# A change to a kernel

A Trainium2 kernel in raw Bass. Each change is traced through the code before it is run; then its result is given, and at the end why.

## The inputs

From the reference program:

~~~python
D_MODEL = 1024
BATCH = 1
SEQ = 512
DEPTH = 1
CHUNK = 64
N_MEM = 256
MIX_WIDTH = D_MODEL
M_WIDTH = MIX_WIDTH // 2
M_HEADS = 4
M_HDIM = M_WIDTH // M_HEADS
M_CONV = 4
F_BIAS_LO = 3.0
F_BIAS_HI = 6.0
R_WIDTH = MIX_WIDTH - M_WIDTH
R_HDIM = 64
R_HEADS = R_WIDTH // R_HDIM
R_DECAY_LORA = 64
R_AAA_LORA = 64
R_GATE_LORA = 160
DECAY_SCALE = math.exp(-0.5)
X_HEADS = 4
X_HDIM = D_MODEL // X_HEADS
D_FF = 2816
FFN_CONV = 3
NORM_EPS = 1e-6
GN_EPS = 64e-5
M_COLS = 4 * M_WIDTH + 2 * M_HEADS
R_COLS = 3 * R_WIDTH + R_DECAY_LORA + R_AAA_LORA + R_GATE_LORA
IN_COLS = M_COLS + R_COLS
MEM_LEN = 256
ROPE_THETA = 500000.0
EPS = 1e-6
NEG = -1e30
Q_BLOCK = 128
N_BRANCH = 3
BRANCH_WIDTH = 512
A_HEADS = 8
A_HEAD_DIM = 64
A_ROT = A_HEAD_DIM // 4
IDX_HEADS = 8
IDX_DIM = 64
IDX_ROT = IDX_DIM // 4
TOPK_MAX = 256
B_HEADS = 8
B_NOPE = 64
B_ROPE = 32
B_VDIM = 64
B_QK = B_NOPE + B_ROPE
B_Q_RANK = 384
B_KV_RANK = 256
M_HEAD_DIM = 128
_drawn_inputs = setup_inputs
def setup_inputs(seed=0):
    out = dict(first_inputs(seed))
    for name, value in second_inputs(seed + 1).items():
        if name != "x":
            out[name + "_2"] = value
    return out
def setup_inputs(seed=0):
    import zlib
    import numpy as np
    out = dict(_drawn_inputs(seed))
    spreads = {}
    factors = {'norm_mix': 2.811,
     'm_conv_b': 7.819,
     'm_norm_g': 6.73,
     'r_a0': 3.293,
     'r_kk': 8.0,
     'r_gn_g': 7.506,
     'r_gn_b': 6.72,
     'norm_x': 8.0,
     'norm_mem': 8.0,
     'norm_ffn': 3.866,
     'f_conv_b': 5.644,
     'norm_final': 2.756,
     'g_norm_2': 7.951,
     'g_qn_a_2': 8.0,
     'g_kn_a_2': 8.0,
     'g_cq_2': 8.0,
     'g_ckv_2': 8.0,
     'g_qn_b_2': 8.0,
     'g_kn_b_2': 8.0,
     'g_mem_2': 8.0,
     'g_qn_m_2': 8.0,
     'g_kn_m_2': 8.0}
    for name, (base, spread) in spreads.items():
        noise = np.random.default_rng([zlib.crc32(name.encode()), seed]).standard_normal(out[name].shape)
        drawn = base * np.exp(spread * noise) if base else spread * noise
        out[name] = __import__('jax').numpy.asarray(drawn.astype(out[name].dtype))
    for name, factor in factors.items():
        out[name] = (out[name] * factor).astype(out[name].dtype)
    return out
~~~

## The kernel

This version passes the check below. Parts that the changes do not touch are left out, as marked.

~~~python
import math
from collections import namedtuple
from contextlib import ExitStack, contextmanager
import numpy as np
import concourse.bass as bass
from concourse import mybir
F32 = mybir.dt.float32
F32R = mybir.dt.float32r
I32 = mybir.dt.int32
ALU = mybir.AluOpType
ACT = mybir.ActivationFunctionType
AX = mybir.AxisListType.X
P = 128
S = 512
D = 1024
DT = D // P
ST = S // P
MEM = 256
# ... lines 19 to 22 left out
MW, MH, MHD = 512, 4, 128
RW, RH, RHD = 512, 8, 64
CH = 64
NCH = S // CH
PAIRS = RW // P
LORA_G = 160
CHOOSE_STEPS = 8
GATES = 3
# ... lines 31 to 36 left out
AH, AHD, AROT = 8, 64, 16
BH, BNOPE, BROPE, BV, BQK = 8, 64, 32, 64, 96
MAX_ROWS = 2 * BH
# ... lines 40 to 46 left out
SLOTS = 4
PARTS = 4
LEAD = PARTS - 1
def feature_tile(mat, col, cols=P, rows=D, row=0):
    return [b for r in range(0, rows, P) for b in padded([(mat, row + r, min(P, rows - r), col, cols)])]
def padded(blocks, before=0):
# ... lines 53 to 92 left out
            plan.append(("gate", feature_tile(w2, C_GATE + n * D + m * P)))
# ... lines 94 to 127 left out
    cols = []
    def put(name, vec, size=P, start=0):
        vec = np.asarray(vec).reshape(-1)
# ... lines 131 to 169 left out
    cols = np.arange(2 * MAX_ROWS)[None, :]
# ... lines 171 to 203 left out
    def inc(self):
        self.total += 1
        return self.sem, 1
    def ge(self, n):
        return self.sem, self.base + n
    def all(self):
        return self.sem, self.base + self.total
class Kernel:
    def __init__(self, nc, ctx):
        self.nc, self.ctx, self.counters, self.names = nc, ctx, {}, 0
# ... lines 214 to 226 left out
    def sbuf(self, ctx, name, shape, dt=F32, high=False):
# ... lines 228 to 249 left out
    def const(self, name, rows=P):
        at, n = self.const_at[name]
        return self.consts[0:rows, at:at + n]
    def vec(self, name, tile=0, rows=P):
        c = VECTORS[name] + tile
        return self.vecs[0:rows, c:c + 1]
# ... lines 256 to 288 left out
    def small_load(self):
        return self.small_landed, self.small
    def tile_ready(self, t):
        return self.low_ready, t + 1
class Halves:
    def __init__(self, hi, lo):
        self.hi, self.lo = hi, lo
    def __getitem__(self, at):
        return Halves(self.hi[at], self.lo[at])
def halves(k, ctx, name, shape, high=False):
# ... lines 299 to 311 left out
    def emit(k, pe, t0, bank, arriving=None):
# ... lines 313 to 325 left out
    def __init__(self, name, emit, engine, take, tiles=1, then=None):
        self.name, self.emit, self.engine, self.take, self.tiles, self.then = name, emit, engine, take, tiles, then
def project(k, jobs, arriving=None, before=None, after=None, banks=8, beside=None, beside_at=None, first_act=None):
    taken = {"act": k.counter("bank_taken_act"), "dve": k.counter("bank_taken_dve")}
# ... lines 330 to 408 left out
        self.taken = k.taken_in_background
# ... lines 410 to 435 left out
    def act(self, act, steps):
        for at in range(self.act_at, min(self.act_at + steps, DT * len(self.jobs))):
            i, kt = divmod(at, DT)
            if kt == 0:
                if i:
                    self.take(act, i - 1)
                self.k.split_high(act, self.tile(i) + 1 + LEAD)
            self.act_at = at + 1
# ... lines 444 to 469 left out
    def act(self, act, steps):
        pass
def project_tokens(k, name, x, tokens, take, ktiles=DT, width=512, before=None):
    nt = tokens // P
# ... lines 474 to 476 left out
    out_taken = k.counter("bank_taken_act")
# ... lines 478 to 504 left out
class Norms:
    def __init__(self, k, ctx, groups, n=S, per=1, room=None, landed=None, tag="", names=(), kept=None, sum_bank=0, mean_bank=None, turn_bank=4, wides=None, turn_banks=None):
        self.sum_bank, self.turn_bank, self.turn_banks = sum_bank, turn_bank, turn_banks or wides or 3
# ... lines 508 to 510 left out
        nt = n // P
        self.landed = landed
        self.k, self.groups, self.n, self.per, self.nt = k, groups, n, per, nt
        self.tiles = [(g, first, last) + tile for g, (size, members) in enumerate(groups)
                      for first, last, tile in [(m == 0, m == len(members) - 1, t) for m, t in enumerate(members)]]
# ... lines 516 to 518 left out
        if room is None:
            room = k.sbuf(ctx, k.fresh("norm_room"), [P, 7, n])
        self.multi = len(groups[0][1]) > 1
        self.W = 2 if room.shape[1] >= 6 else 1
        added = self.W + (len(groups) if self.multi else 0)
# ... lines 524 to 526 left out
        self.wide = room[:, 0:self.W].rearrange("p g (j m) -> p g j m", m=P)
        self.added, self.sq, self.whole = room[:, self.W:], room[:, added:], room[:, self.W:]
        self.sums = None if self.multi else room[0:len(groups) * per, 6, :]
        self.squares, uses, done = [], 0, {"square_act": 0, "square_pool": 0}
        for i, (g, first, last, src, dst, rows, gain) in enumerate(self.tiles):
            name = "square_pool" if self.by_pool[i] else "square_act"
            done[name] += 1
            if self.multi and first:
                self.squares.append((self.added[0:rows, g, :], None, name, done[name]))
# ... lines 536 to 541 stand in the diff
        G = self.named
        return G("norm_low").ge((i + 1) // 2) if i % 2 else G("low_dve").ge(i // 2 + 1)
    def all_ready(self, pe):
        for i in range(max(0, len(self.tiles) - 2), len(self.tiles)):
            pe.wait_ge(*self.ready(i))
    def act(self, act, beside=None):
        self.act_squares(act, beside)
        self.act_roots(act)
        if not self.k.split_h:
            self.k.split_high(act, 1)
        self.act_parts(act)
    def act_squares(self, act, beside=None, begin=0, end=MAX_ROWS):
        k, nc, G, n, nt, per, tiles = self.k, self.k.nc, self.named, self.n, self.nt, self.per, self.tiles
        for i, (g, first, last, src, dst, rows, gain) in enumerate(tiles):
            if begin <= i < end and not self.by_pool[i]:
                square, use = self.squares[i][0:2]
                if use is not None and use >= self.R:
                    act.wait_ge(*G("added" if self.multi else "sums_ready").ge(use - self.R + 1))
                if self.landed:
                    act.wait_ge(*self.landed(i))
                nc.scalar.activation(square, src, ACT.Square).then_inc(*G("square_act").inc())
        if beside:
            beside.act(act)
    def act_roots(self, act):
        self.act_root(act)
        self.act_wide(act, 0, len(self.groups) - self.plain)
    def act_root(self, act):
        k, nc, G, n, nt, per, tiles = self.k, self.k.nc, self.named, self.n, self.nt, self.per, self.tiles
        act.wait_ge(*G("mean_ready" if self.multi else "means_turned").ge(1))
        cols = len(self.groups) * per
        means = self.st[:] if self.multi else k.banks[self.mean_bank][:, 0:nt * cols].rearrange("p (j c) -> p j c", c=cols)
        nc.scalar.activation(self.st[:], means, ACT.Sqrt).then_inc(*G("root_ready").inc())
    def act_wide(self, act, begin, end):
        k, nc, G, n, nt, per, tiles = self.k, self.k.nc, self.named, self.n, self.nt, self.per, self.tiles
        for g in range(self.plain + begin, self.plain + end):
            rows, m = self.groups[g][1][0][2], g - self.plain
            act.wait_ge(*G("rstd_ready").ge(1))
            if m >= self.W:
                act.wait_ge(*G("turned_ready").ge(m - self.W + 1))
            for h in range(per):
                last = nc.scalar.copy(self.wide[:, m % self.W, :, h * RHD:(h + 1) * RHD] if per == 2 else self.wide[:, m % self.W, :, 0:rows],
                                      self.st[:, :, g * per + h:g * per + h + 1].to_broadcast([P, nt, RHD if per == 2 else rows]))
            last.then_inc(*G("wide_ready").inc())
    def act_parts(self, act):
        k, nc, G, n, nt, per, tiles = self.k, self.k.nc, self.named, self.n, self.nt, self.per, self.tiles
# ... lines 587 to 595 left out
    def pool_squares(self, pool):
        k, nc, G, n, nt, per, tiles = self.k, self.k.nc, self.named, self.n, self.nt, self.per, self.tiles
        for i, (g, first, last, src, dst, rows, gain) in enumerate(tiles):
            if self.by_pool[i]:
                square, use = self.squares[i][0:2]
                if use is not None and use >= self.R:
                    pool.wait_ge(*G("added" if self.multi else "sums_ready").ge(use - self.R + 1))
                if self.landed:
                    pool.wait_ge(*self.landed(i))
                nc.gpsimd.tensor_tensor(square, src, src, ALU.mult).then_inc(*G("square_pool").inc())
    def pool_parts(self, pool):
        k, nc, G, n, nt, per, tiles = self.k, self.k.nc, self.named, self.n, self.nt, self.per, self.tiles
# ... lines 608 to 617 left out
    def pe_sums(self, pe):
        k, nc, G, n, nt, per, tiles = self.k, self.k.nc, self.named, self.n, self.nt, self.per, self.tiles
# ... lines 620 to 623 left out
        for i, (g, first, last, src, dst, rows, gain) in enumerate(tiles):
# ... lines 625 to 636 left out
                                 square, start=(i == 0), stop=(i == len(tiles) - 1)).then_inc(*G("sums_ready").inc())
# ... lines 638 to 643 left out
        k, nc, G = self.k, self.k.nc, self.named
# ... lines 645 to 651 left out
    def pe_turns(self, pe, begin=0, end=MAX_ROWS):
        k, nc, G, n, nt, per, tiles = self.k, self.k.nc, self.named, self.n, self.nt, self.per, self.tiles
        for g in range(self.plain + begin, min(self.plain + end, len(self.groups))):
            rows, m = self.groups[g][1][0][2], g - self.plain
            pe.wait_ge(*G("wide_ready").ge(m + 1))
            if m >= self.turn_banks:
                pe.wait_ge(*G("normed").ge(m - self.turn_banks + 1))
            for j in range(nt):
                mm = nc.tensor.transpose(k.banks[self.turn_bank + m % self.turn_banks][0:rows, j * P:(j + 1) * P], self.wide[:, m % self.W, j, 0:rows],
                                         k.const("ident"))
            mm.then_inc(*G("turned_ready").inc())
# ... lines 663 to 668 left out
    def dve_adds(self, dve):
        k, nc, G, n, nt, per, tiles = self.k, self.k.nc, self.named, self.n, self.nt, self.per, self.tiles
        if self.landed:
            dve.wait_ge(*self.landed(None))
        if self.multi:
            for i, (g, first, last, src, dst, rows, gain) in enumerate(tiles):
                if not first:
                    square, use, name, count = self.squares[i]
                    dve.wait_ge(*G(name).ge(count))
                    if tiles[i - 1][1]:
                        dve.wait_ge(*G("square_act").ge(self.squares[i - 1][3]))
                    elif use:
                        dve.wait_ge(*G("added").ge(use))
                    nc.vector.tensor_tensor(self.added[0:rows, g, :], self.added[0:rows, g, :], square,
                                            ALU.add).then_inc(*G("added").inc())
    def dve_roots(self, dve):
        self.dve_means(dve)
        self.dve_rstd(dve)
    def dve_means(self, dve):
        k, nc, G, n, nt, per, tiles = self.k, self.k.nc, self.named, self.n, self.nt, self.per, self.tiles
        dve.wait_ge(*G("sums_ready").ge(len(self.groups)))
        g0 = 0
        if not self.multi:
            nc.vector.tensor_scalar(self.sums, k.banks[self.sum_bank][0:len(self.groups) * per, 0:n], 1.0 / self.groups[0][0], EPS,
                                    ALU.mult, ALU.add).then_inc(*G("mean_ready").inc())
            g0 = len(self.groups)
        while g0 < len(self.groups):
            size, g1 = self.groups[g0][0], g0
            while g1 < len(self.groups) and self.groups[g1][0] == size:
                g1 += 1
            cols = slice(g0 * per, g1 * per)
            ins = nc.vector.tensor_scalar(self.st[:, :, cols], k.psum[:, self.sum_bank:self.sum_bank + nt, cols], 1.0 / size, EPS, ALU.mult, ALU.add)
            g0 = g1
        if self.multi:
            ins.then_inc(*G("mean_ready").inc())
    def dve_rstd(self, dve):
        k, nc, G, per = self.k, self.k.nc, self.named, self.per
        dve.wait_ge(*G("root_ready").ge(1))
        nc.vector.reciprocal(self.st[:], self.st[:]).then_inc(*G("rstd_ready").inc())
        if self.kept:
            count, roots, factor = self.kept
            dve.wait_ge(*G("rstd_ready").ge(1))
            nc.vector.tensor_scalar(roots, self.st[:, :, 0:count * per], factor, None, ALU.mult)
    def dve_parts(self, dve, begin, end):
        k, nc, G, n, nt, per, tiles = self.k, self.k.nc, self.named, self.n, self.nt, self.per, self.tiles
# ... lines 714 to 756 left out
def rms_norm(k, ctx, src, dst, gain, n=S, tiles=DT, room=None, landed=None, tag=""):
    return Norms(k, ctx, [(tiles * P, [(src[:, t, 0:n], dst[:, t, 0:n], P, k.vec(gain, t)) for t in range(tiles)])], n,
                 room=room, landed=landed, tag=tag)
# ... lines 760 to 772 left out
class Gating:
    def __init__(self, k, y, z, sg, dst, tiles):
        self.k, self.y, self.z, self.sg, self.dst, self.tiles = k, y, z, sg, dst, tiles
    def act_gated(self, act):
        G = self.k.counter
# ... lines 778 to 782 left out
    def act_gates(self, act):
        G = self.k.counter
        for m in range(DT):
            self.k.nc.scalar.activation(self.sg[:, m, :], self.sg[:, m, :], ACT.Sigmoid).then_inc(*G("gate_ready").inc())
# ... lines 787 to 795 left out
class Splitting:
    def __init__(self, k, src, dst, tiles):
        self.k, self.src, self.dst, self.tiles = k, src, dst, tiles
    def ready(self, t):
        return self.k.counter("low_made").ge(t + 1)
    def all_ready(self, pe):
        pe.wait_ge(*self.ready(self.tiles - 1))
    def pe(self, pe):
        pass
    def act(self, act):
        for t in range(self.tiles):
            self.k.nc.scalar.copy(self.dst.hi[:, t, :], self.src[:, t, :]).then_inc(*self.k.counter("high_made").inc())
# ... lines 808 to 817 left out
        self.tiles, self.banks = -(-ktiles // 8), [bank]
# ... lines 819 to 821 left out
        cols = slice(step % 8 * P, (step % 8 + 1) * P)
# ... lines 823 to 827 left out
    def __init__(self, name, x, tokens, banks, dst, ktiles=DT, width=512):
        self.name, self.x, self.banks, self.dst, self.ktiles, self.width = name, x, banks, dst, ktiles, width
        self.engine, self.nt, self.per = "act", tokens // P, SLOT // width
        self.tiles = ktiles // self.per
# ... lines 832 to 836 left out
        cols = slice(kt % self.per * self.width, (kt % self.per + 1) * self.width)
# ... lines 838 to 843 left out
class Fill:
    def __init__(self, k, jobs, arriving=None, first=None):
        self.k, self.jobs, self.arriving, self.at_pe, self.at_act = k, jobs, arriving, 0, 0
# ... lines 847 to 853 left out
    def taken(self, j):
        return self.counters[self.jobs[j].engine].ge(sum(job.engine == self.jobs[j].engine for job in self.jobs[:j + 1]))
# ... lines 856 to 880 left out
    def act(self, act, steps):
        for j, i in self.plan[self.at_act:self.at_act + steps]:
            job = self.jobs[j]
            if i == 0 and j:
                self.take(act, None, j - 1)
            if i == 0 or job.steps[i - 1][0] != job.steps[i][0]:
                self.split(act, j, job.steps[i][0])
        self.at_act += steps
# ... lines 889 to 893 left out
def mixer(k, x_ctx, y_ctx):
    nc = k.nc
    k.y = k.sbuf(y_ctx, "y", [P, DT, S])
    with ExitStack() as in_ctx:
        rkv = k.sbuf(in_ctx, "rkv", [P, 3 * PAIRS, S])
        gd = k.sbuf(in_ctx, "gd", [P, 2, S])
        lora_g = k.sbuf(in_ctx, "lora_g", [P, 2, RW])
        k.keep_share = k.sbuf(in_ctx, "keep_share", [P, 15])
        decay = k.sbuf(in_ctx, "decay", [P, PAIRS, NCH])
        value_ctx = in_ctx.enter_context(ExitStack())
        qk = [k.sbuf(value_ctx, f"qk{h}", [P, 2, S]) for h in range(MH - 1)]
        tiles = [k.x[:, i, :] for i in range(4)] + [q[:, i, :] for q in qk for i in range(2)] + [k.y[:, i, :] for i in (6, 7)]
        values = [tiles[0:3], tiles[3:6], [*tiles[6:8], tiles[10]], [*tiles[8:10], tiles[11]]]
        with ExitStack() as m_ctx:
            h = halves(k, m_ctx, "h", [P, DT, S])
            v, e = k.sbuf(m_ctx, "m_v", [P, ST, MW]), k.sbuf(m_ctx, "m_e", [P, 4, S])
            qk = qk + [k.sbuf(m_ctx, f"qk{MH - 1}", [P, 2, S])]
            wa, lora = k.sbuf(m_ctx, "wa", [P, S]), k.sbuf(m_ctx, "lora_wa", [P, RW])
            o = k.sbuf(m_ctx, "m_o", [P, MH, S])
            topb, lowb, hm = k.sbuf(m_ctx, "top_b", [P, S]), k.sbuf(m_ctx, "floor_b", [P, S]), k.sbuf(m_ctx, "m_hm", [P, S])
            u_col = k.sbuf(m_ctx, "u_col", [P, ST, MH])
            normed = rms_norm(k, m_ctx, k.x, h, "norm_mix", room=rkv, landed=k.inputs_landed, tag="memory_")
        with ExitStack() as ctx:
            with ExitStack() as pair_ctx:
                lanes = [Lane(k, pair_ctx, lane) for lane in range(2)]
# ... lines 919 to 933 stand in the diff
    e, topb, lowb, hm, u_col = rooms
    sent, put, made, expd = G("score_ready"), G("rows_spread"), G("arg_ready"), G("exp_ready")
    prob, summed, meaned = G("prob_ready"), G("num_den_ready"), G("mean_ready")
    rooted, normed = G("root_ready"), G("head_ready")
    width = [S - j * P for j in range(ST)]
    SPREAD, SCORE, NUM, DEN, FILLS = 0, (1, 2), 3, 4, (5, 6)
    def gate_rows(dve, chain, bank):
        chain(nc.vector.tensor_scalar(ipre, bank[0:MH, :], k.vec("bias_i", 0, MH), None, ALU.add))
        nc.vector.tensor_scalar(fpre, bank[32:32 + MH, :], k.vec("bias_f", 0, 32 + MH)[32:32 + MH], None,
                                ALU.add).then_inc(*G("gate_taken").inc())
# ... lines 944 to 966 left out
    fill = Fill(k, jobs, arriving)
    GATES_JOB, WA, VALUES, UNITS = (2 * MH + i for i in range(4))
    arrived = lambda pair, part: fill.taken(names.index(f"{part}{pair.p}"))
    LAST = len(jobs) - 1
# ... lines 971 to 987 left out
        nc.tensor.matmul(k.banks[SPREAD], k.const("ident", MH)[:, h:h + 1].to_broadcast([MH, P]), row,
                         start=True, stop=True).then_inc(*put.inc())
# ... lines 990 to 1051 left out
    def norm_end(dve, chain, h):
        chain(nc.vector.scalar_tensor_tensor(out=hm[:], in0=hm[:], scalar=k.vec("m_norm_g", h), in1=rs, op0=ALU.mult, op1=ALU.mult))
        dve.wait_ge(*fill.taken(names.index(f"o{h}")))
        nc.vector.tensor_tensor(y[:, h, :], hm[:], o[:, h, :], ALU.mult).then_inc(*normed.inc())
    def weigh(dve, chain, n):
# ... lines 1057 to 1060 left out
        chain(nc.vector.scalar_tensor_tensor(out=ed, in0=k.banks[SCORE[n % 2]][:, 0:width[j]], scalar=MHD ** -0.5, in1=ed,
                                             op0=ALU.mult, op1=ALU.mult))
        nc.vector.tensor_tensor(e[:, n % 4, 0:P], e[:, n % 4, 0:P], k.const("key_le_query"), ALU.mult).then_inc(*prob.inc())
    def argument(dve, chain, n):
# ... lines 1065 to 1067 left out
        if n >= 4:
            dve.wait_ge(*summed.ge(n - 3))
# ... lines 1070 to 1072 left out
    with k.stage() as block:
        @block.sync
        def _(sp):
# ... lines 1076 to 1078 left out
            k.load_small(sp, lora[:], k.lora[:, 0, :])
            k.load_small(sp, lora_g[:], k.lora[:, 1:3, :])
            k.lora_landed = k.small_load()
            k.prefetch(sp, k.used)
# ... lines 1083 to 1088 stand in the diff
            fill.pe(pe, (2 * MH + 2 + ST) * DT)
            pe.wait_ge(*G("rows_ready").ge(1))
            for t in range(ST):
                last = nc.tensor.matmul(k.banks[SPREAD][:, t * MH:(t + 1) * MH], u[:, t * P:(t + 1) * P],
                                        k.const("ident", MH)[:, 0:MH], start=True, stop=True)
            last.then_inc(*G("turned_ready").inc())
            spread_top(pe, 0)
            pe.wait_ge(*fill.taken(VALUES))
# ... lines 1097 to 1099 left out
            for n in range(MH * ST):
# ... lines 1101 to 1103 left out
                nc.tensor.matmul(k.banks[SCORE[n % 2]][:, 0:width[j]], qk[h][:, 1, j * P:(j + 1) * P],
                                 qk[h][:, 0, j * P:S], start=True, stop=True).then_inc(*sent.inc())
# ... lines 1106 to 1150 left out
        def _(act):
# ... lines 1152 to 1167 left out
            act.wait_ge(*fill.taken(WA))
            nc.scalar.activation(wa[0:64, :], wa[0:64, :], ACT.Tanh).then_inc(*G("tanh_ready").inc())
# ... lines 1170 to 1193 left out
            fill.take(act, None, LAST - 1)
            fill.split(act, LAST)
            take_low(act, MH - 1)
            norm_functions(act, MH - 1, 0)
            core.act_turned(act, 0, 0, range(2))
            norm_functions(act, MH - 1, 1)
# ... lines 1200 to 1211 stand in the diff
            chain = Chain(dve, G("dve_step"))
            arriving.dve(dve)
# ... lines 1214 to 1218 left out
            dve.wait_ge(*G("gate_taken").ge(1))
# ... lines 1220 to 1232 left out
            dve.wait_ge(*G("turned_ready").ge(1))
            nc.vector.tensor_copy(u_col[:].rearrange("p t h -> p (t h)"), k.banks[SPREAD][:, 0:ST * MH]).then_inc(*G("turned_taken").inc())
# ... lines 1235 to 1253 left out
            fill.take(dve, chain, LAST)
            norm_values(dve, chain, MH - 1, 1)
            last_pair.dve(dve, 3, arrived)
            core.dve_masks(dve, 0, 0, 0)
            norm_values(dve, chain, MH - 1, 2)
            core.dve_masks(dve, 0, 0, 1)
            core.dve_masks(dve, 0, 0, 2)
            norm_values(dve, chain, MH - 1, 3)
            norm_end(dve, chain, MH - 1)
# ... lines 1263 to 1268 stand in the diff
            arriving.pool(pool)
            for n in range(MH * ST + 1):
                k.split_low(pool, fill.first[UNITS + n] + 1 + LEAD)
                for pair, step in prep(n):
                    pair.pool(pool, step)
            core.pool_begin(pool, 0, 0)
# ... lines 1275 to 1280 stand in the diff
    chain(nc.vector.tensor_scalar(dst, bank[at:at + rows, :], k.keep_share[0:rows, VECTORS[mu] - VECTORS["mu_rkv"] + tile:][:, 0:1],
                                  None, ALU.mult))
    return nc.vector.scalar_tensor_tensor(out=dst[:, 1:S], in0=bank[at:at + rows, 0:S - 1], scalar=k.vec(mu, tile, rows),
                                          in1=dst[:, 1:S], op0=ALU.mult, op1=ALU.add)
class Operands:
    def __init__(self, k, p, rkv, wa, lora, decay, values):
        self.k, self.p, self.wa, self.lora, self.decay = k, p, wa, lora, decay
        self.alpha, self.beta, self.kappa = values
        self.c, self.a, self.t1, self.t2 = (k.x[:, 4 + i, :] for i in range(4))
        self.r, self.rho, self.v = (rkv[:, i * PAIRS + p, :] for i in range(3))
        self.kr = self.rho
    def pe(self, pe, step):
        k, nc, G, p = self.k, self.k.nc, self.k.counter, self.p
        cols = slice(p * P, (p + 1) * P)
        if step == 0:
# ... lines 1296 to 1299 left out
            nc.tensor.matmul(k.banks[7], self.lora[0:64, cols], self.wa[0:64, :], start=True, stop=True).then_inc(*G("lora_ready").inc())
        if step == 1:
            pe.wait_ge(*G("squared").ge(p + 1))
            pe.wait_ge(*G("gates_ready").ge(2 * p + 2))
            nc.tensor.matmul(k.banks[7], k.const("ones_half"), self.t1, start=True, stop=True).then_inc(*G("sums_ready").inc())
        if step == 2:
            pe.wait_ge(*G("bonus_terms").ge(p + 1))
            nc.tensor.matmul(k.banks[7], k.const("ones_half"), self.t1, start=True, stop=True).then_inc(*G("sums_ready").inc())
    def pe_late(self, pe, step):
        k, nc, G, p = self.k, self.k.nc, self.k.counter, self.p
# ... lines 1310 to 1313 left out
    def act(self, act, step):
        k, nc, G, p = self.k, self.k.nc, self.k.counter, self.p
        if step == 0:
            act.wait_ge(*G("lora_ready").ge(2 * p + 1))
            nc.scalar.activation(self.c, k.banks[7], ACT.Sigmoid, bias=k.vec("r_w0", p)).then_inc(*G("gates_ready").inc())
# ... lines 1319 to 1332 left out
    def dve(self, dve, step, arrived):
        k, nc, G, p = self.k, self.k.nc, self.k.counter, self.p
        chain = Chain(dve, G("dve_step"))
# ... lines 1336 to 1363 left out
        if step == 3:
# ... lines 1365 to 1369 left out
            dve.wait_ge(*G("sums_ready").ge(2 * p + 2))
# ... lines 1371 to 1373 left out
        k, nc, G, p = self.k, self.k.nc, self.k.counter, self.p
# ... lines 1375 to 1380 left out
class Pair:
    def __init__(self, k, p, rkv, decay, values):
        self.p, self.decay = p, decay
        self.alpha, self.beta, self.kappa = values
        self.rho, self.v = rkv[:, PAIRS + p, :], rkv[:, 2 * PAIRS + p, :]
# ... lines 1386 to 1389 left out
class Lane:
    def __init__(self, k, ctx, lane):
        self.k, self.lane = k, lane
# ... lines 1393 to 1399 left out
        self.pairs = [b.rearrange("p (u t) -> p u t", u=ST) for b in k.banks]
# ... lines 1401 to 1407 left out
        return LaneBanks([1, 2, 5, 3], [(6, 4), (1, 2), (5, 3)], 6) if g == self.lane == 0 else self.usual
    def count(self, name):
# ... lines 1410 to 1416 stand in the diff
    chunk = lambda u, c: slice(u * P + c * CH, u * P + (c + 1) * CH)
    quad = lambda t, c, e, u: t[HALF[c], e, u, :]
# ... lines 1419 to 1422 left out
    def pe_turn(pe, g, nth, parts):
        lane, own = groups[g][nth]
        C = lane.count
        for i in parts:
# ... lines 1427 to 1429 left out
            last.then_inc(*C("turned_ready").inc())
    def pe_products(pe, g, nth):
        lane, own = groups[g][nth]
# ... lines 1433 to 1450 left out
        lane = lanes[nth]
# ... lines 1452 to 1519 left out
        lane = lanes[nth]
# ... lines 1521 to 1530 left out
        lane = lanes[nth]
# ... lines 1532 to 1549 left out
    def dve_masks(dve, g, nth, step):
        lane = lanes[nth]
        C = lane.count
        chain = Chain(dve, G("dve_step"))
        if step < 2:
            dve.wait_ge(*C("product_ready").ge(3 * g + step + 1))
            for e in range(2):
                dst = (lane.lbk, lane.mbk)[step]
                nc.vector.tensor_tensor(dst[:, e], lane.units[lane.banks(g).products[step][e]],
                                        over(k.const(("before", "upto")[step]), 2, ST), ALU.mult).then_inc(*C("masked_ready").inc())
# ... lines 1560 to 1573 left out
    def dve_parts(dve, g, lane, own):
        C, p = lane.count, own.p
        dve.wait_ge(*C("parts_ready").ge(g + 1))
        query = own.rho.rearrange("p (u c t) -> p u c t", u=ST, c=2)
        for c in range(2):
            nc.vector.tensor_tensor(query[:, :, c, :], lane.units[lane.out_banks[0][c]][:, 0], query[:, :, c, :],
                                    ALU.add).then_inc(*C("query_added").inc())
        for c in range(2):
            s = lane.units[lane.out_banks[1][c]]
            nc.vector.tensor_tensor(step_T[:, p, c::2], s[:, 0], over(eye, ST), ALU.add)
            nc.vector.tensor_tensor(gain[:, p, c::2], s[:, 1], own.decay[:, p, c::2].unsqueeze(2).to_broadcast([P, ST, CH]),
                                    ALU.mult).then_inc(*C("part_added").inc())
    def pool_begin(pool, g, nth):
        lane = lanes[nth]
# ... lines 1588 to 1591 left out
        nc.gpsimd.tensor_tensor(lane.invT[:], lane.lbk[:, :, 0], over(k.const("level1"), 2, ST), ALU.mult).then_inc(*C("invT_begun").inc())
        pool.wait_ge(*C("invT_begun").ge(2 * g + 1))
        nc.gpsimd.tensor_tensor(lane.invT[:], over(eye, 2, ST), lane.invT[:], ALU.subtract).then_inc(*C("invT_begun").inc())
    def pool_level(pool, g, lane, i):
        C = lane.count
        if i >= 2:
            pool.wait_ge(*C("cx_ready").ge(len(LEVELS) * g + i - 1))
# ... lines 1599 to 1604 stand in the diff
        pe.wait_ge(*lanes[0].count("z_taken").ge(g + 1))
    def pe_rest(pe, g):
        for other in lanes:
# ... lines 1608 to 1620 stand in the diff
            pe.wait_ge(*other.count("part_added").ge(2 * g))
            pe.wait_ge(*other.count("part_copied").ge(2 * g))
        for i in range(2):
            if i:
                pe_lane_free(pe, g)
            pe_turn(pe, g, i, range(4))
            pe_products(pe, g, i)
# ... lines 1628 to 1636 stand in the diff
    def act_group(act, g):
        for i in range(2):
            act_turned(act, g, i, range(4))
            act_z(act, g, i)
        act_rest(act, g)
    def dve_rest(dve, g):
# ... lines 1643 to 1648 stand in the diff
        for i in range(2):
            for step in range(3):
                dve_masks(dve, g, i, step)
# ... lines 1652 to 1656 left out
    def pool_group(pool, g):
        for i in range(2):
            pool_begin(pool, g, i)
# ... lines 1660 to 1696 stand in the diff
                                      decay[:, :, c].unsqueeze(2).to_broadcast([P, PAIRS, CH]), ALU.mult))
        nc.vector.tensor_tensor(state[:, c + 1], state[:, c + 1], gain[:, :, c, :], ALU.add).then_inc(*G("state_ready").inc())
# ... lines 1699 to 1722 stand in the diff
                for c in range(NCH):
                    for rows in half:
                        last = nc.tensor.matmul(k.banks[2 + p][rows, c * CH:(c + 1) * CH], state[rows, c, p, :],
                                                query[p][rows, c * CH:(c + 1) * CH], start=True, stop=True)
                last.then_inc(*G("output_ready").inc())
            for p in range(PAIRS):
                fill.pe(pe, 2)
                pe.wait_ge(*G("output_taken").ge(p + 1))
                nc.tensor.matmul(k.banks[p], k.const("ones_half"), y[p], start=True, stop=True).then_inc(*G("sums_ready").inc())
            for p in range(PAIRS):
                fill.pe(pe, 4)
                pe.wait_ge(*G("square_ready").ge(p + 1))
                nc.tensor.matmul(k.banks[p], k.const("ones_half"), square[p], start=True, stop=True).then_inc(*G("sums_ready").inc())
# ... lines 1736 to 1749 stand in the diff
            for p in range(PAIRS):
                fill.act(act, 4)
                act.wait_ge(*G("sums_ready").ge(PAIRS + p + 1))
                nc.scalar.activation(square[p], k.banks[p], ACT.Sqrt, bias=k.vec("gn_eps"), scale=1.0 / RHD).then_inc(*G("root_ready").inc())
            fill.end_act(act)
        @block.vector
# ... lines 1756 to 1770 stand in the diff
                nc.vector.tensor_tensor(y[p], k.banks[2 + p], y[p], ALU.add).then_inc(*G("output_taken").inc())
            for p in range(PAIRS):
                dve.wait_ge(*G("sums_ready").ge(p + 1))
                nc.vector.scalar_tensor_tensor(out=y[p], in0=k.banks[p], scalar=-1.0 / RHD, in1=y[p], op0=ALU.mult,
                                               op1=ALU.add).then_inc(*G("centred_ready").inc())
            for p in range(PAIRS):
                dve.wait_ge(*G("root_ready").ge(p + 1))
                chain(nc.vector.reciprocal(square[p], square[p]))
                chain(nc.vector.scalar_tensor_tensor(out=y[p], in0=y[p], scalar=k.vec("r_gn_g", p), in1=square[p],
# ... lines 1780 to 1790 stand in the diff
    nc = k.nc
    project(k, [Job(name, feature_major(x, ktiles), "dve", lambda e, c, b, m=m: nc.vector.tensor_tensor(
        k.x[:, m, :], k.x[:, m, :], b, ALU.add), tiles) for m in range(DT)], arriving, before, after)
class Unit:
    def __init__(self, pairs, keys, value, width, out, row=0, mask=None, scale=None):
        self.scale = scale
        self.pairs, self.keys, self.value, self.width, self.out, self.row, self.mask = (
            pairs, keys, value, width, out, row, mask)
def attend(k, units, scale, background=Idle(), pace=0):
    nc, G = k.nc, k.counter
    n = len(units)
    scored, maxed, expd, scaled = G("score_ready"), G("max_ready"), G("exp_ready"), G("prob_ready")
    turned, copied, summed, taken = G("turned_ready"), G("turned_taken"), G("sum_ready"), G("out_taken")
    NS, NB = 4, 3
    TURN, SUM = 3, 4
    with ExitStack() as ctx:
# ... lines 1807 to 1809 left out
        with k.stage() as block:
            @block.tensor
            def _(pe):
                for i in range(n + SUM):
# ... lines 1814 to 1822 left out
                    if 0 <= i - TURN < n:
                        m, un = i - TURN, units[i - TURN]
                        pe.wait_ge(*scaled.ge(m + 1))
# ... lines 1826 to 1828 left out
                            last = nc.tensor.transpose(k.banks[3 + m % 2][:, c:c + P], s[:, m % NS, c:c + P], k.const("ident"))
# ... lines 1830 to 1905 left out
def attend_pairs(k, units, values, outs, background):
    nc, G = k.nc, k.counter
    n = len(units)
    scored, maxed, expd, scaled = G("score_ready"), G("max_ready"), G("exp_ready"), G("prob_ready")
    turned, copied, summed, taken = G("turned_ready"), G("turned_taken"), G("sum_ready"), G("out_taken")
# ... lines 1911 to 1948 left out
                                last = nc.tensor.transpose(k.banks[3 + e][:, c:c + P], s[:, u % NS, c:c + P], k.const("ident"))
# ... lines 1950 to 2006 left out
class LateNorm:
    def __init__(self, k, h, gain, root, squares, total, bank):
        self.k, self.h, self.gain, self.root, self.squares, self.total, self.bank = k, h, gain, root, squares, total, bank
    def act_tile(self, act, m, free=None):
        k, nc, G = self.k, self.k.nc, self.k.counter
# ... lines 2012 to 2018 left out
    def act_root(self, act):
        k, G = self.k, self.k.counter
        act.wait_ge(*G("summed").ge(1))
        k.nc.scalar.activation(self.root, k.banks[self.bank], ACT.Sqrt, bias=k.vec("eps"), scale=1.0 / D).then_inc(*G("rooted").inc())
    def dve_tile(self, dve, m):
        k, nc, G = self.k, self.k.nc, self.k.counter
# ... lines 2025 to 2031 left out
            nc.vector.tensor_tensor(self.total, self.total, self.squares[:, m % 2, :], ALU.add).then_inc(*G("squares_added").inc())
# ... lines 2033 to 2036 left out
        k, G = self.k, self.k.counter
# ... lines 2038 to 2040 left out
    nc, G = k.nc, k.counter
# ... lines 2042 to 2078 left out
                nc.vector.tensor_tensor(k.x[:, m, :], k.x[:, m, :], bank(m), ALU.add).then_inc(*G("added").inc())
# ... lines 2080 to 2118 left out
def normed_memory(k, ctx, raw, gain, sum_bank=0, turn_bank=4):
    mem = halves(k, ctx, k.fresh("memory_normed"), [P, DT, MEM])
    return mem, Norms(k, ctx, [(D, [(raw[:, t, :], mem[:, t, :], P, k.vec(gain, t)) for t in range(DT)])], MEM,
                      landed=lambda i: k.small_load(), tag="memory_", sum_bank=sum_bank, turn_bank=turn_bank)
# ... lines 2123 to 2139 left out
    nc, G = k.nc, k.counter
# ... lines 2141 to 2178 left out
        nc.vector.tensor_tensor(g, g, root, ALU.mult).then_inc(*G("scaled").inc())
# ... lines 2180 to 2221 left out
                nc.vector.tensor_tensor(k.x[:, m, :], k.x[:, m, :], bank(m), ALU.add).then_inc(*G("added").inc())
# ... lines 2223 to 2231 left out
                nc.vector.tensor_tensor(r, bank(gate_job(f)), root, ALU.mult).then_inc(*G("gate_taken").inc())
# ... lines 2233 to 2333 left out
    def ge(self, n):
        return self.count.ge(self.before + n)
# ... lines 2336 to 2371 left out
    def act(self, act):
        k, nc, G = self.k, self.k.nc, self.k.counter
        act.wait_ge(*G("angle_ready").ge(1))
        nc.scalar.activation(self.sin, self.cos, ACT.Sin)
        nc.scalar.activation(self.cos, self.cos, ACT.Abs).then_inc(*G("abs_ready").inc())
        act.wait_ge(*G("cos_arg_ready").ge(1))
        nc.scalar.activation(self.cos, self.cos, ACT.Sin).then_inc(*G("rope_ready").inc())
# ... lines 2379 to 2419 left out
    def pe_sums(self, pe, banks):
        k, G = self.k, self.k.counter
        pe.wait_ge(*G("squares_added").ge(DT - 1 + 2 * (DT - 1)))
        for total, bank in zip(self.totals, banks):
            k.nc.tensor.matmul(k.banks[bank], k.const("ones"), total, start=True, stop=True).then_inc(*G("summed").inc())
# ... lines 2425 to 2473 left out
def select_keys(k, qk, qi, ki, wi, wiT, v, chosen, cos, sin, y, sg, gained_matrix, q_scale, background, fill):
    nc, G = k.nc, k.counter
    norms_ctx = ExitStack()
    with norms_ctx, ExitStack() as ctx:
# ... lines 2478 to 2484 left out
        FIRST, LAST = 5, 13
# ... lines 2486 to 3271 left out
~~~

## The check

Each version is built for the chip and then run in the instruction-level simulator with its race detector on. The run must end, and the outputs must be finite and agree with the reference within bounds. A version can fail by a data race, a semaphore race, a deadlock, NaN or inf, wrong values, a read of memory that it has not written, or a refusal by the build. The simulator fills memory that was never written with NaN and refuses most reads of bytes that still belong to an earlier tile.

## Change 1, to the kernel above

~~~diff
--- before.py
+++ after.py
@@ -536,6 +536,8 @@
             else:
                 self.squares.append((self.sq[0:rows, uses % self.R, :], uses, name, done[name]))
                 uses += 1
+    def into(self, dst):
+        self.tiles = [tile[:4] + (dst[:, i, :],) + tile[5:] for i, tile in enumerate(self.tiles)]
     def named(self, name):
         return self.k.counter(self.names.get(name, self.tag + name))
     def ready(self, i):
@@ -919,15 +921,20 @@
                 step_T = k.sbuf(ctx, "step_T", [P, PAIRS, NCH, CH])
                 gain = k.sbuf(ctx, "gain", [P, PAIRS, NCH, CH])
             raw = k.x[:, 4:8, :].rearrange("p a (b n) -> p (a b) n", n=MEM)
-            core = rwkv_core(k, [Pair(k, p, rkv, decay, values[p]) for p in range(PAIRS)], lanes, step_T, gain, gd)
+            norm = Norms(k, ctx, [(D, [(raw[:, t, :], Halves(None, None), P, k.vec("norm_mem", t)) for t in range(DT)])], MEM,
+                         room=k.x[:, 0:4, :].rearrange("p a (b n) -> p (a b) n", n=MEM), landed=lambda i: k.raw_landed, tag="memory_",
+                         names=CORE_NORM, sum_bank=6, turn_bank=3)
+            core = rwkv_core(k, [Pair(k, p, rkv, decay, values[p]) for p in range(PAIRS)], lanes, step_T, gain, gd, lora_g, rkv, norm)
             mlstm(k, h, normed, qk, v, o, rkv, wa, gd, lora, lora_g,
-                  [Operands(k, p, rkv, wa, lora, decay, values[p]) for p in range(PAIRS)], (e, topb, lowb, hm, u_col), core, raw)
+                  [Operands(k, p, rkv, wa, lora, decay, values[p]) for p in range(PAIRS)], (e, topb, lowb, hm, u_col), core, raw, norm)
             value_ctx.close()
             state = k.sbuf(ctx, "state", [P, NCH, PAIRS, CH])
             k.x_key = k.sbuf(x_ctx, "x_key", [P, DT, MEM])
             k.x_value = k.sbuf(x_ctx, "x_value", [P, MEM // P, D])
-            rwkv_outputs(k, ctx, state, step_T, gain, rkv, decay, gd, lora_g, raw)
-def mlstm(k, h_in, arriving, qk, v, o, rkv, wa, gd, lora, lora_g, pairs, rooms, core, raw):
+            rwkv_outputs(k, ctx, state, step_T, gain, rkv, decay, norm)
+CORE_NORM = dict(square_act="summed", square_pool="swapped", added="squares_added", sums_ready="sum_ready", mean_ready="max_ready",
+                 root_ready="scaled", rstd_ready="rotated", wide_ready="out_taken")
+def mlstm(k, h_in, arriving, qk, v, o, rkv, wa, gd, lora, lora_g, pairs, rooms, core, raw, norm):
     nc, G, y = k.nc, k.counter, k.y
     tmp, run, top, low, ipre, fpre, u = (y[0:MH, i, :] for i in range(7))
     sq, rs = y[:, MH, :], y[:, MH + 1, :]
@@ -1083,6 +1090,7 @@
             sp.wait_ge(*G("operands_made").ge(PAIRS))
             sp.wait_ge(*G("values_made").ge(2 * PAIRS))
             k.load_small(sp, raw, k.memT)
+            k.raw_landed = k.small_load()
         @block.tensor
         def _(pe):
             arriving.pe(pe)
@@ -1200,12 +1208,13 @@
             core.act_turned(act, 0, 0, range(2, 4))
             norm_functions(act, MH - 1, 2)
             core.act_z(act, 0, 0)
+            act.wait_ge(*fill.taken(LAST))
+            nc.scalar.activation(gd[:, 0, :], gd[:, 0, :], ACT.Sigmoid).then_inc(*G("stepped").inc())
+            nc.scalar.activation(gd[0:LORA_G - P, 1, :], gd[0:LORA_G - P, 1, :], ACT.Sigmoid).then_inc(*G("stepped").inc())
             core.act_turned(act, 0, 1, range(4))
             core.act_z(act, 0, 1)
-            act.wait_ge(*fill.taken(LAST))
-            nc.scalar.activation(gd[:, 0, :], gd[:, 0, :], ACT.Sigmoid)
-            nc.scalar.activation(gd[0:LORA_G - P, 1, :], gd[0:LORA_G - P, 1, :], ACT.Sigmoid)
             core.act_rest(act, 0)
+            norm.act_squares(act)
             core.act_group(act, 1)
         @block.vector
         def _(dve):
@@ -1263,6 +1272,7 @@
             for step in range(3):
                 core.dve_masks(dve, 0, 1, step)
             core.dve_rest(dve, 0)
+            norm.dve_adds(dve)
             core.dve_group(dve, 1)
         @block.gpsimd
         def _(pool):
@@ -1275,6 +1285,7 @@
             k.split_low(pool, k.used + LEAD)
             core.pool_begin(pool, 0, 1)
             core.pool_rest(pool, 0)
+            norm.pool_squares(pool)
             core.pool_group(pool, 1)
 def shifted(k, dve, chain, bank, dst, mu, tile, rows=P, at=0):
     nc = k.nc
@@ -1410,7 +1421,7 @@
         return self.k.counter(f"{name}{self.lane}")
 Core = namedtuple("Core", "pe_turn pe_products pe_z pe_lane_free pe_rest pe_group act_turned act_z act_rest act_group "
                           "dve_masks dve_rest dve_group pool_begin pool_rest pool_group")
-def rwkv_core(k, pairs, lanes, step_T, gain, gd):
+def rwkv_core(k, pairs, lanes, step_T, gain, gd, lora_g, rkv, norm):
     nc, G, ident = k.nc, k.counter, k.const("ident")
     eye = k.const("eye")
     groups = [list(zip(lanes, pairs[2 * g:2 * g + 2])) for g in range(PAIRS // 2)]
@@ -1599,6 +1610,17 @@
         nc.gpsimd.tensor_tensor(lane.part[i % 2], lane.lbk[:, :, 0], over(k.const(f"level{LEVELS[i]}"), 2, ST),
                                 ALU.mult).then_inc(*C("part_ready").inc())
     n = len(LEVELS)
+    def pe_gates(pe, g):
+        pe.wait_ge(*G("stepped").ge(2))
+        for i in range(2):
+            cols = slice((2 * g + i) * P, (2 * g + i + 1) * P)
+            nc.tensor.matmul(k.banks[6 + i], lora_g[:, 0, cols], gd[:, 0, :], start=True, stop=False)
+            nc.tensor.matmul(k.banks[6 + i], lora_g[0:LORA_G - P, 1, cols], gd[0:LORA_G - P, 1, :], start=False,
+                             stop=True).then_inc(*G("output_ready").inc())
+    def act_gates(act, g):
+        for i in range(2):
+            act.wait_ge(*G("output_ready").ge(2 * g + i + 1))
+            nc.scalar.copy(rkv[:, 2 * PAIRS + 2 * g + i, :], k.banks[6 + i]).then_inc(*G("output_taken").inc())
     def pe_lane_free(pe, g):
         pe.wait_ge(*lanes[0].count("masked_ready").ge(4 * g + 4))
         pe.wait_ge(*lanes[0].count("inv_ready").ge(n * g + 1))
@@ -1608,13 +1630,21 @@
             pe.wait_ge(*other.count("masked_ready").ge(4 * g + 4))
             pe.wait_ge(*other.count("inv_ready").ge(n * g + 1))
             pe.wait_ge(*other.count("z_taken").ge(g + 1))
+        pe_gates(pe, g)
         for i in range(n):
             for lane, own in groups[g]:
                 pe_cx(pe, g, lane, i)
             for lane, own in groups[g]:
                 pe_xcx(pe, g, lane, i)
+            if g and i == 1:
+                pe.wait_ge(*G("output_taken").ge(PAIRS))
+                norm.pe_sums(pe)
         for lane, own in groups[g]:
             pe_wu(pe, g, lane)
+            if lane.lane:
+                pe.wait_ge(*G("output_taken").ge(2 * g + 2))
+                if g:
+                    pe.wait_ge(*norm.named("mean_ready").ge(1))
             pe_parts(pe, g, lane)
     def pe_group(pe, g):
         for other in lanes:
@@ -1628,9 +1658,14 @@
             pe_z(pe, g, i)
         pe_rest(pe, g)
     def act_rest(act, g):
+        act_gates(act, g)
         for i in range(n):
             for lane, own in groups[g]:
                 act_cx(act, g, lane, i)
+            if g and i == 2:
+                norm.act_root(act)
+            if g and i == 4:
+                norm.act_wide(act, 0, 1)
         for lane, own in groups[g]:
             act_wu(act, g, lane)
             act_parts(act, g, lane, own)
@@ -1643,6 +1678,10 @@
         for i in range(n):
             for lane, own in groups[g]:
                 dve_level(dve, g, lane, i)
+            if g and i == 1:
+                norm.dve_means(dve)
+            if g and i == 3:
+                norm.dve_rstd(dve)
         for lane, own in groups[g]:
             dve_parts(dve, g, lane, own)
     def dve_group(dve, g):
@@ -1660,37 +1699,25 @@
         pool_rest(pool, g)
     return Core(pe_turn, pe_products, pe_z, pe_lane_free, pe_rest, pe_group, act_turned, act_z, act_rest, act_group,
                 dve_masks, dve_rest, dve_group, pool_begin, pool_rest, pool_group)
-def rwkv_outputs(k, ctx, state, step_T, gain, rkv, decay, gd, lora_g, raw):
+def rwkv_outputs(k, ctx, state, step_T, gain, rkv, decay, norm):
     nc, G = k.nc, k.counter
     half = [slice(0, CH), slice(CH, P)]
     bank = [b[:, 0:PAIRS * CH].rearrange("p (q v) -> p q v", q=PAIRS) for b in k.banks]
     bonus, query, gate = ([rkv[:, i * PAIRS + p, :] for p in range(PAIRS)] for i in range(3))
     square, y = query, [k.y[:, 4 + p, :] for p in range(PAIRS)]
     mem = halves(k, ctx, "memory_normed", [P, DT, MEM])
-    raw_landed = k.small_load()
-    norm = Norms(k, ctx, [(D, [(raw[:, t, :], mem[:, t, :], P, k.vec("norm_mem", t)) for t in range(DT)])], MEM,
-                 landed=lambda i: raw_landed, tag="memory_", sum_bank=4, turn_bank=3)
+    norm.into(mem)
     fill = Fill(k, [FeatureFill("x_k", mem, 6 + t % 2, "act", lambda e, c, b, t=t: nc.scalar.copy(k.x_key[:, t, :], b), MEM)
                     for t in range(DT)] +
                 [TokenFill("x_v", mem, MEM, banks, k.x_value[:, :, half * 512:(half + 1) * 512])
                  for half, banks in enumerate(((6, 7), (4, 5)))], norm)
-    GATE_STEPS, STEP_FILL = PAIRS, 5
+    FILL_FROM, STEP_FILL = 1, 5
     def pe_step(pe, c):
         pe.wait_ge(*G("state_ready").ge(c + 1))
         for p in range(PAIRS):
             for rows in half:
                 last = nc.tensor.matmul(bank[c % 2][rows, p, :], step_T[rows, p, c, :], state[rows, c, p, :], start=True, stop=True)
         last.then_inc(*G("stepped").inc())
-    def pe_gate(pe, p):
-        cols = slice(p * P, (p + 1) * P)
-        if p >= 2:
-            pe.wait_ge(*G("gate_taken").ge(p - 1))
-        nc.tensor.matmul(k.banks[6 + p % 2], lora_g[:, 0, cols], gd[:, 0, :], start=True, stop=False)
-        nc.tensor.matmul(k.banks[6 + p % 2], lora_g[0:LORA_G - P, 1, cols], gd[0:LORA_G - P, 1, :], start=False,
-                         stop=True).then_inc(*G("gate_ready").inc())
-    def act_gate(act, p):
-        act.wait_ge(*G("gate_ready").ge(p + 1))
-        nc.scalar.copy(gate[p], k.banks[6 + p % 2]).then_inc(*G("gate_taken").inc())
     def dve_step(dve, chain, c):
         dve.wait_ge(*G("stepped").ge(c + 1))
         chain(nc.vector.tensor_tensor(state[:, c + 1], bank[c % 2],
@@ -1699,24 +1726,19 @@
     with k.stage() as block:
         @block.sync
         def _(sp):
-            sp.wait_ge(*norm.named("whole_ready").ge(DT))
+            norm.all_ready(sp)
             sp.dma_start(k.x[:], k.xT).then_inc(k.small_landed, 16)
             k.small += 16
             k.prefetch(sp, k.used)
             sp.wait_ge(k.small_landed, k.small)
         @block.tensor
         def _(pe):
+            for j in range(norm.nt):
+                last = nc.tensor.transpose(k.banks[norm.turn_bank][:, j * P:(j + 1) * P], norm.wide[:, 0, j, :], k.const("ident"))
+            last.then_inc(*norm.named("turned_ready").inc())
             for c in range(NCH - 1):
                 pe_step(pe, c)
-                if c == 1:
-                    norm.pe_sums(pe)
-                if c == 2:
-                    norm.pe_turns(pe)
-                if c < GATE_STEPS:
-                    pe_gate(pe, c)
-                else:
-                    if c == GATE_STEPS:
-                        pe.wait_ge(*G("gate_taken").ge(PAIRS))
+                if c >= FILL_FROM:
                     fill.pe(pe, STEP_FILL)
             pe.wait_ge(*G("state_ready").ge(NCH))
             for p in range(PAIRS):
@@ -1736,14 +1758,8 @@
             fill.end_pe(pe)
         @block.scalar
         def _(act):
-            norm.act_squares(act)
-            act_gate(act, 0)
-            norm.act_roots(act)
-            act_gate(act, 1)
             norm.act_parts(act)
-            act_gate(act, 2)
-            act_gate(act, 3)
-            fill.act(act, STEP_FILL * (NCH - 1 - GATE_STEPS) + 2 * PAIRS)
+            fill.act(act, STEP_FILL * (NCH - 1 - FILL_FROM) + 2 * PAIRS)
             for p in range(PAIRS):
                 act.wait_ge(*G("centred_ready").ge(p + 1))
                 nc.scalar.activation(square[p], y[p], ACT.Square).then_inc(*G("square_ready").inc())
@@ -1756,15 +1772,12 @@
         def _(dve):
             chain = Chain(dve, G("dve_step"))
             nc.vector.memset(state[:, 0], 0.0).then_inc(*G("state_ready").inc())
-            norm.dve_adds(dve)
+            norm.dve_parts(dve, 0, 2)
             dve_step(dve, chain, 0)
+            norm.dve_parts(dve, 2, 6)
             dve_step(dve, chain, 1)
-            norm.dve_roots(dve)
-            dve_step(dve, chain, 2)
-            norm.dve_parts(dve, 0, 4)
-            dve_step(dve, chain, 3)
-            norm.dve_parts(dve, 4, DT)
-            for c in range(4, NCH - 1):
+            norm.dve_parts(dve, 6, DT)
+            for c in range(2, NCH - 1):
                 dve_step(dve, chain, c)
             for p in range(PAIRS):
                 dve.wait_ge(*G("output_ready").ge(p + 1))
@@ -1780,11 +1793,9 @@
                                                      op0=ALU.mult, op1=ALU.mult))
                 chain(nc.vector.scalar_tensor_tensor(out=y[p], in0=y[p], scalar=k.vec("r_gn_b", p), in1=bonus[p],
                                                      op0=ALU.add, op1=ALU.add))
-                dve.wait_ge(*G("gate_taken").ge(p + 1))
                 nc.vector.tensor_tensor(y[p], gate[p], y[p], ALU.mult)
         @block.gpsimd
         def _(pool):
-            norm.pool_squares(pool)
             norm.pool_parts(pool)
             k.split_low(pool, k.used + LEAD)
 def add_to_x(k, name, x, ktiles=DT, tiles=1, arriving=None, before=None, after=None):
~~~

### Trace

1. Hunks in order.
   - `into` replaces field 4 of each norm tile.
   - `mixer` builds `norm` before the core, with room `k.x[:, 0:4, :]`, sum bank 6, turn bank 3 and renamed counters.
   - The sync block records `k.raw_landed`.
   - ACT's sigmoids on `gd` move earlier and increment `stepped`. Squares on ACT and Pool, and adds on DVE, go between groups 0 and 1.
   - The core gains `pe_gates`/`act_gates` on banks 6 and 7 and sums, means, root, reciprocal and wide copy inside group 1.
   - `rwkv_outputs` loses its gates and first norm half, starts with two transposes, begins fill at c = 1, and waits `norm.all_ready(sp)`.

2. Tuple shape. A tile is `(g, first, last, src, dst, rows, gain)`, so `tile[:4] + (dst[:, i, :],) + tile[5:]` replaces exactly `dst`. The placeholder `Halves(None, None)` is not indexed by any printed method that runs in the first stage. `norm.into(mem)` precedes the block that emits the parts. This closes.

3. Room. `k.x[:, 0:4, :]` split by 256 gives [128, 8, 256], so W = 2, one group, and `added` = 3. `wide` is slots 0-1 (x tile 0), the accumulator is slot 2, the squares are slots 3-7, and `whole` is slots 2-7. `wide[:, 0, j, :]` has j = 0, 1 and 128 columns, which matches nt = 2.

4. Are those x tiles dead? `values[0] = tiles[0:3]` and `values[1]` begins with x3, so they belong to pairs 0 and 1, which are group 0. ACT squares come after `act_rest(act, 0)`, whose last work is `act_parts`, behind PE's group 0 output. Pool squares come after `pool_rest(pool, 0)`, where `pool_level` waits `cx_ready` for i >= 2. Those cx matmuls follow PE's turns and products in a queue whose matmuls complete in order, as the Trainium skill's TensorE page states. Whether `pe_wu` or `pe_parts` reads alpha, beta or kappa directly is left out. The core transposes its operands first, and nothing printed shows a later direct read.

5. Source arrival. `k.load_small(sp, raw, k.memT)` is followed by `k.raw_landed = k.small_load()`, traced before the ACT, DVE and Pool blocks. The lambda therefore finds the value. Each square waits `self.landed(i)`, and `dve_adds` waits `landed(None)`. The count is the full sum of small loads, so no early partial count meets it.

6. Counter names. `CORE_NORM` maps sums to `sum_ready`, while `Operands` uses `sums_ready`, so they differ. The local variable `summed` in `mlstm` is counter `num_den_ready`, not `summed`. `mean_ready` and `root_ready` of the heads are replaced by `max_ready` and `scaled`. The arriving norm also has tag `memory_`, but every count the new norm uses in this stage is renamed. `turned_ready` and `norm_low` under that tag are first used by the new norm in the next stage, where `ge` adds a base.

7. Sigmoids. ACT waits `fill.taken(LAST)`, and DVE performs `fill.take(dve, chain, LAST)` before its core masks. ACT already issued `fill.split(act, LAST)`. No cycle forms. PE waits `stepped` >= 2, so both halves of `gd` are complete.

8. Gate banks. In `pe_rest` both lanes' `masked_ready`, `inv_ready` and `z_taken` are waited before `pe_gates`. Group 0 raises `output_ready` to 2 and group 1 to 4; `act_gates` waits 1, 2 and then 3, 4. ACT reads bank 6 while PE may write bank 7, which are different banks. Lane 1's parts wait `output_taken` 2g+2. The banks of cx, xcx and wu are left out. The copy overwrites `v` of the two pairs after PE's turns.

9. Group 1 schedule. PE finishes i = 0 and 1, waits `output_taken` 4, and sums into banks 6 and 7 (`sum_bank + nt` = 8). DVE finishes level 1, then takes means. ACT after cx 2 takes the root, DVE after level 3 the reciprocal, and ACT after cx 4 copies wide. Each wait points to an instruction issued without needing its waiter: xcx 3 needs cx 3, which follows the root, which needs only level 1's sums. `LEVELS` is not printed; the level-1 start on 64-token chunks suggests five entries, so i = 4 would be reached. PE waits `mean_ready` before lane 1 writes the bank again.

10. Where is `st`? `norm` is built at the indentation after `pair_ctx` ends, whereas `step_T` and `gain` were placed inside it. A small statistics tile allocated from `ctx` there could take freed lane bytes while the core still uses lanes. The allocation line of `self.st` is left out, as is the allocator, so this stays open and cannot be followed to a failure. It is the chief doubt.

11. Output stage. The two transposes read `wide` from the previous stage and write bank 3. State steps use banks 0 and 1, and fill uses 6 and 7 first. Output into bank 3 follows `state_ready` of NCH, issued after all `dve_parts`. Fill counts: PE 5 × 6 + 2 × 4 = 38, and ACT 5 × (7 − 1) + 8 = 38.

12. Fill progress. At c = 1 PE has already raised `stepped` 2 before it fills, so DVE can finish step 1 and parts 6-8 whatever the fill waits. At c = 6 the pattern is the same.

13. Overwrite of `k.x`. `all_ready` waits tiles 6 and 7: `low_dve` 4 and `norm_low` 4. Even tiles are covered by the first and odd by the second. A low half needs the high half, so ACT's reads of `whole` precede. The transposes precede through `turned_ready`. The reload is ordered.

14. Removed waits. `gate_taken` goes with its producers; the gates are now written before the stage ends, so DVE's final multiply needs none.

15. Weighing. No printed line shows a certain fault. The riskiest new access is the square written over group 0's x tiles, ordered on ACT by `act_parts` and on Pool by `cx_ready`. The placement of `st` from step 10 is the remaining risk, which would show as a data race on lane memory. The forecast is a pass, with moderate confidence.

Verdict before the run: it passes the check (chance of passing: 60 in 100).

### Result

The version failed with a data race.

~~~text
RaceCondition: Single-core race (core 0)
WRITE(rstd_2_94) without proper synchronization with prior op READ(lbk0_76) which is Pool instruction #80, but this WRITE is only synchronized with Pool instructions through #77.
Prior Instruction I-4432 :  PL TensorTensor wait:S[cx_ready0]>=7 out=[dt.float32@wu0_82_set+512:[[1024, 128], [64, 2], [128, 4], [1, 64]]] in=[dt.float32@lbk0_76_set:[[1024, 128], [512, 2], [1, 256]], dt.float32@consts_50_set+1024:[[2466, 128], [0, 2], [0, 4], [1, 64]]] op=AluOpType.mult  update:S[part_ready0]++1
Current Instruction I-4244 : DVE TensorScalarPtr wait:S[sum_ready]>=1 out=[dt.float32@rstd_2_94_set:[[2, 128], [1, 2]]] in=[dt.float32@banks_set+3072:[[4096, 128], [512, 2]], 0.0009765625, 0.000001] op0=AluOpType.mult reverse0=False op1=AluOpType.add reverse1=False apply_transpose=False is_tensor_scalar_addr=False is_scalar_tensor_tensor=False is_tensor_tensor_scan=False negate_second_output=False  update:S[max_ready]++1
~~~

## Trying a fix

Step 10 found this. `rstd_2_94` is the norm's `self.st`, allocated after `pair_ctx` freed `lbk0_76`. DVE's `sum_ready` >= 1 write is ordered only behind Pool #77, while Pool #80 still reads `lbk0`. Building `raw` and `norm` inside `pair_ctx` gives `st` separate bytes.

~~~diff
--- before.py
+++ after.py
@@ -921,8 +921,8 @@
                 step_T = k.sbuf(ctx, "step_T", [P, PAIRS, NCH, CH])
                 gain = k.sbuf(ctx, "gain", [P, PAIRS, NCH, CH])
-            raw = k.x[:, 4:8, :].rearrange("p a (b n) -> p (a b) n", n=MEM)
-            norm = Norms(k, ctx, [(D, [(raw[:, t, :], Halves(None, None), P, k.vec("norm_mem", t)) for t in range(DT)])], MEM,
-                         room=k.x[:, 0:4, :].rearrange("p a (b n) -> p (a b) n", n=MEM), landed=lambda i: k.raw_landed, tag="memory_",
-                         names=CORE_NORM, sum_bank=6, turn_bank=3)
+                raw = k.x[:, 4:8, :].rearrange("p a (b n) -> p (a b) n", n=MEM)
+                norm = Norms(k, ctx, [(D, [(raw[:, t, :], Halves(None, None), P, k.vec("norm_mem", t)) for t in range(DT)])], MEM,
+                             room=k.x[:, 0:4, :].rearrange("p a (b n) -> p (a b) n", n=MEM), landed=lambda i: k.raw_landed, tag="memory_",
+                             names=CORE_NORM, sum_bank=6, turn_bank=3)
             core = rwkv_core(k, [Pair(k, p, rkv, decay, values[p]) for p in range(PAIRS)], lanes, step_T, gain, gd, lora_g, rkv, norm)
             mlstm(k, h, normed, qk, v, o, rkv, wa, gd, lora, lora_g,
~~~

With the lanes still allocated, `st` cannot share bytes with `lbk0` or any other lane tile, and `ctx` keeps it for the output stage, as it does `step_T` and `gain`. It adds two fp32 values per partition to the peak, so space should hold. It may now lie over a freed `m_ctx` tile, whose uses precede group 1. Left-out waits in the norm's second half could still hide a second fault. Chance of passing: 83 in 100.

The patched version passed the check.

The pass confirms that, with `raw` and `norm` built inside `pair_ctx`, no race remains that the check reports; the patched version was not run on a chip. It cures the fault by placement, adds no wait and keeps every part of the change. It gives up only the reuse of lane bytes for `st`. That `st` may lie over a freed `m_ctx` tile was a guess about the left-out allocator, which the pass neither shows nor excludes.

## Why change 1 failed

The rule is the code's own scoping: a tile may share bytes with whatever closed contexts, nested ones included, have already given back, so it has to be taken while the buffers in use beside it are still held, or waits, a drain or a barrier have to put its first write after their last use. Before the change, `rwkv_outputs` built its norm for a stage that came after the core, where the freed lane memory had no user left.

Engines run independently, and unsynchronized access to the same memory is a real hazard by the Trainium skill's architecture page. DVE could overwrite masked products that Pool's later levels have yet to read.

The trace in hindsight. Step 10 found the place and then dropped it: "so this stays open and cannot be followed to a failure." The printed code carried it further. `Norms` uses `self.st` for means, roots and reciprocals, and `dve_means` writes it in group 1 after level 1, while `pool_level` has later levels that read `lane.lbk`. `dve_means` waits on the sums alone, which says nothing of those levels. The allocation line of `self.st` and the allocator were unprinted, so the overlap was likely rather than proved.

Step 15 then forecast a pass over a doubt that step 10 had called the chief one. Step 9 followed the waits for deadlock, and the patched version bears it out that each is met; it did not ask what `st` shares bytes with.

To carry over. When a change moves work into an earlier stage, check that every tile it allocates, small hidden tiles such as statistics included, either is taken while the buffers live in that stage are still held or is first written only after waits, a drain or a barrier that follow the last use of the bytes it may reuse. The lanes rely on the second way if they lie over `m_ctx` tiles, since they too are built after `m_ctx` is closed and are used in the stage that `mlstm` opens.
